# A change to a kernel

A Trainium2 kernel in Tile. Each change is traced through the code before it is run; then its result is given, and at the end why.

## The reference

~~~python
import math
import jax, jax.numpy as jnp
from jax import lax
import numpy as np
D_MODEL = 1024
BATCH = 1
SEQ = 1024
DEPTH = 2
N_A_LAYERS = DEPTH // 2
N_B_LAYERS = DEPTH - N_A_LAYERS
GLA_HEADS = 4
GLA_DK = D_MODEL // 2
GLA_DV = D_MODEL
GLA_HK = GLA_DK // GLA_HEADS
GLA_HV = GLA_DV // GLA_HEADS
GLA_GATE_RANK = 16
GLA_GATE_NORM = 16.0
GLA_CHUNK = 64
DIFF_HEADS = 8
DIFF_HD = D_MODEL // (2 * DIFF_HEADS)
DIFF_VD = 2 * DIFF_HD
DIFF_QK = DIFF_HEADS * 2 * DIFF_HD
DIFF_V = DIFF_HEADS * DIFF_VD
Q_BLOCK = 128
ROPE_THETA = 10000.0
D_FF = 2816
CONV_WIDTH = 3
EPS = 1e-6
kernel_name = 'yoco_gla_diffattn_convffn'
def rmsnorm(x, w):
    xf = x.astype(jnp.float32)
    y = xf * lax.rsqrt(jnp.mean(xf * xf, axis=-1, keepdims=True) + EPS)
    return (y * w.astype(jnp.float32)).astype(x.dtype)
def rope_tables(seq):
    pos = jnp.arange(seq, dtype=jnp.float32)
    inv = ROPE_THETA ** (-jnp.arange(0, DIFF_HD, 2, dtype=jnp.float32) / DIFF_HD)
    f = pos[:, None] * inv[None, :]
    emb = jnp.concatenate([f, f], axis=-1)
    return jnp.cos(emb), jnp.sin(emb)
def apply_rope(x, cos, sin):
    c = cos[None, :, None, None, :]
    s = sin[None, :, None, None, :]
    x1, x2 = jnp.split(x, 2, axis=-1)
    rot = jnp.concatenate([-x2, x1], axis=-1)
    return (x.astype(jnp.float32) * c + rot.astype(jnp.float32) * s).astype(x.dtype)
def gla_mix(h, w_qkvg, w_gk1, w_gk2, b_gk, onorm_w, w_o):
    B, S, _ = h.shape
    C = GLA_CHUNK
    N = S // C
    proj = h @ w_qkvg
    q, k, v, g = jnp.split(proj, [GLA_DK, 2 * GLA_DK, 2 * GLA_DK + GLA_DV], axis=-1)
    gk = jax.nn.log_sigmoid(((h @ w_gk1) @ w_gk2 + b_gk).astype(jnp.float32)) / GLA_GATE_NORM
    def heads_k(t):
        return t.astype(jnp.float32).reshape(B, N, C, GLA_HEADS, GLA_HK).transpose(0, 3, 1, 2, 4)
    q = heads_k(q) * (GLA_HK ** -0.5)
    k = heads_k(k)
    gk = heads_k(gk)
    v = v.astype(jnp.float32).reshape(B, N, C, GLA_HEADS, GLA_HV).transpose(0, 3, 1, 2, 4)
    b = jnp.cumsum(gk, axis=3)
    b_last = b[:, :, :, -1:, :]
    q_in = q * jnp.exp(b)
    k_in = k * jnp.exp(-b)
    k_end = k * jnp.exp(b_last - b)
    causal = jnp.tril(jnp.ones((C, C), dtype=bool))
    scores = jnp.einsum('bhncd,bhnjd->bhncj', q_in, k_in)
    scores = jnp.where(causal, scores, 0.0)
    o_intra = jnp.einsum('bhncj,bhnje->bhnce', scores, v)
    contrib = jnp.einsum('bhncd,bhnce->bhnde', k_end, v)
    decay = jnp.exp(b_last[:, :, :, 0, :])
    def step(state, inp):
        d, c = inp
        return d[..., None] * state + c, state
    init = jnp.zeros((B, GLA_HEADS, GLA_HK, GLA_HV), jnp.float32)
    _, s_prev = lax.scan(step, init, (jnp.moveaxis(decay, 2, 0), jnp.moveaxis(contrib, 2, 0)))
    s_prev = jnp.moveaxis(s_prev, 0, 2)
    o_inter = jnp.einsum('bhncd,bhnde->bhnce', q_in, s_prev)
    o = (o_intra + o_inter).transpose(0, 2, 3, 1, 4).reshape(B, S, GLA_HEADS, GLA_HV)
    o = rmsnorm(o.astype(h.dtype), onorm_w).reshape(B, S, GLA_DV)
    o = o * jax.nn.silu(g)
    return o @ w_o
def shared_kv(h, kv_norm_w, w_kv, cos, sin):
    B, S, _ = h.shape
    kv = rmsnorm(h, kv_norm_w) @ w_kv
    k, v = jnp.split(kv, [DIFF_QK], axis=-1)
    k = apply_rope(k.reshape(B, S, DIFF_HEADS, 2, DIFF_HD), cos, sin)
    v = v.reshape(B, S, DIFF_HEADS, DIFF_VD)
    return k, v
def diff_attn(h, k_sh, v_sh, w_q, lam_p, subln_w, w_o, lam_init, cos, sin):
    B, S, _ = h.shape
    q = apply_rope((h @ w_q).reshape(B, S, DIFF_HEADS, 2, DIFF_HD), cos, sin)
    lp = lam_p.astype(jnp.float32)
    lam = jnp.exp(jnp.sum(lp[0] * lp[1])) - jnp.exp(jnp.sum(lp[2] * lp[3])) + lam_init
    nqb = S // Q_BLOCK
    qb = jnp.moveaxis(q.reshape(B, nqb, Q_BLOCK, DIFF_HEADS, 2, DIFF_HD), 1, 0)
    kpos = jnp.arange(S)
    scale = DIFF_HD ** -0.5
    def block(args):
        qblk, i = args
        s = jnp.einsum('bqhcd,bkhcd->bhcqk', qblk, k_sh).astype(jnp.float32) * scale
        qpos = i * Q_BLOCK + jnp.arange(Q_BLOCK)
        mask = kpos[None, :] <= qpos[:, None]
        s = jnp.where(mask[None, None, None], s, -jnp.inf)
        p = jax.nn.softmax(s, axis=-1)
        a = p[:, :, 0] - lam * p[:, :, 1]
        return jnp.einsum('bhqk,bkhe->bqhe', a.astype(v_sh.dtype), v_sh)
    o = lax.map(block, (qb, jnp.arange(nqb)))
    o = jnp.moveaxis(o, 0, 1).reshape(B, S, DIFF_HEADS, DIFF_VD)
    o = rmsnorm(o, subln_w) * (1.0 - lam_init)
    return o.reshape(B, S, DIFF_V) @ w_o
def conv_ffn(h, w_in, conv_w, conv_b, w_out):
    S = h.shape[1]
    u = h @ w_in
    up = jnp.pad(u, ((0, 0), (CONV_WIDTH - 1, 0), (0, 0)))
    c = sum(up[:, j:j + S, :] * conv_w[j] for j in range(CONV_WIDTH)) + conv_b
    a, g = jnp.split(c, 2, axis=-1)
    return (jax.nn.silu(g) * a) @ w_out
def setup_inputs(seed: int = 0) -> dict:
    key = jax.random.key(seed)
    ks = jax.random.split(key, 24)
    def nrm(k, shape, scale):
        return jax.random.normal(k, shape, jnp.float32) * scale
    def gain(k, shape):
        return 1.0 + 0.02 * jax.random.normal(k, shape, jnp.float32)
    D = D_MODEL
    return {
        'x': nrm(ks[0], (BATCH, SEQ, D), 1.0),
        'attn_norm_w': gain(ks[1], (DEPTH, D)),
        'ffn_norm_w': gain(ks[2], (DEPTH, D)),
        'gla_w_qkvg': nrm(ks[3], (N_A_LAYERS, D, 2 * GLA_DK + 2 * GLA_DV), D ** -0.5),
        'gla_w_gk1': nrm(ks[4], (N_A_LAYERS, D, GLA_GATE_RANK), D ** -0.5),
        'gla_w_gk2': nrm(ks[5], (N_A_LAYERS, GLA_GATE_RANK, GLA_DK), GLA_GATE_RANK ** -0.5),
        'gla_b_gk': nrm(ks[6], (N_A_LAYERS, GLA_DK), 0.1),
        'gla_onorm_w': gain(ks[7], (N_A_LAYERS, GLA_HV)),
        'gla_w_o': nrm(ks[8], (N_A_LAYERS, GLA_DV, D), GLA_DV ** -0.5),
        'kv_norm_w': gain(ks[9], (D,)),
        'w_kv': nrm(ks[10], (D, DIFF_QK + DIFF_V), D ** -0.5),
        'diff_w_q': nrm(ks[11], (N_B_LAYERS, D, DIFF_QK), D ** -0.5),
        'diff_lambda': nrm(ks[12], (N_B_LAYERS, 4, DIFF_HD), 0.1),
        'diff_subln_w': gain(ks[13], (N_B_LAYERS, DIFF_VD)),
        'diff_w_o': nrm(ks[14], (N_B_LAYERS, DIFF_V, D), DIFF_V ** -0.5),
        'ffn_w_in': nrm(ks[15], (DEPTH, D, 2 * D_FF), D ** -0.5),
        'ffn_conv_w': nrm(ks[16], (DEPTH, CONV_WIDTH, 2 * D_FF), CONV_WIDTH ** -0.5),
        'ffn_conv_b': nrm(ks[17], (DEPTH, 2 * D_FF), 0.02),
        'ffn_w_out': nrm(ks[18], (DEPTH, D_FF, D), D_FF ** -0.5),
        'final_norm_w': gain(ks[19], (D,)),
    }
def reference(x, attn_norm_w, ffn_norm_w, gla_w_qkvg, gla_w_gk1, gla_w_gk2, gla_b_gk, gla_onorm_w, gla_w_o,
              kv_norm_w, w_kv, diff_w_q, diff_lambda, diff_subln_w, diff_w_o,
              ffn_w_in, ffn_conv_w, ffn_conv_b, ffn_w_out, final_norm_w):
    S = x.shape[1]
    cos, sin = rope_tables(S)
    h = x
    k_sh = None
    v_sh = None
    for l in range(DEPTH):
        if l == N_A_LAYERS:
            k_sh, v_sh = shared_kv(h, kv_norm_w, w_kv, cos, sin)
        a_in = rmsnorm(h, attn_norm_w[l])
        if l < N_A_LAYERS:
            h = h + gla_mix(a_in, gla_w_qkvg[l], gla_w_gk1[l], gla_w_gk2[l], gla_b_gk[l], gla_onorm_w[l], gla_w_o[l])
        else:
            j = l - N_A_LAYERS
            lam_init = 0.8 - 0.6 * math.exp(-0.3 * l)
            h = h + diff_attn(a_in, k_sh, v_sh, diff_w_q[j], diff_lambda[j], diff_subln_w[j], diff_w_o[j], lam_init, cos, sin)
        h = h + conv_ffn(rmsnorm(h, ffn_norm_w[l]), ffn_w_in[l], ffn_conv_w[l], ffn_conv_b[l], ffn_w_out[l])
    return rmsnorm(h, final_norm_w)
_drawn_inputs = setup_inputs
def setup_inputs(seed=0):
    import zlib
    import numpy as np
    out = dict(_drawn_inputs(seed))
    spreads = {}
    factors = {'ffn_norm_w': 2.716,
     'gla_onorm_w': 3.798,
     'kv_norm_w': 3.954,
     'diff_subln_w': 5.78,
     'final_norm_w': 2.83}
    for name, (base, spread) in spreads.items():
        noise = np.random.default_rng([zlib.crc32(name.encode()), seed]).standard_normal(out[name].shape)
        drawn = base * np.exp(spread * noise) if base else spread * noise
        out[name] = __import__('jax').numpy.asarray(drawn.astype(out[name].dtype))
    for name, factor in factors.items():
        out[name] = (out[name] * factor).astype(out[name].dtype)
    return out
~~~

## The kernel

This version passes the check below. Parts that the changes do not touch are left out, as marked.

~~~python
import math
from collections import deque
from contextlib import ExitStack
import concourse.bass as bass
import concourse.tile as tile
from concourse import mybir
from concourse._compat import with_exitstack
F32 = mybir.dt.float32
F32R = mybir.dt.float32r
BF16 = mybir.dt.bfloat16
AF = mybir.ActivationFunctionType
ALU = mybir.AluOpType
AX = mybir.AxisListType
P = 128
S = 1024
D = 1024
ND = D // P
NB = S // P
HALF = 512
EPS = 1e-6
GH, GK, GV, GR = 4, 128, 256, 16
AH, HD, VD = 8, 64, 128
DFF = 2816
NF = DFF // P
NSLOT = 44
T256 = 7
WIN = 6
LASTF = 4
VGP = 4
OGP = 4
LAM_INIT = 0.8 - 0.6 * math.exp(-0.3 * 1)
NEG = -3.0e38
# ... lines 33 to 59 left out
):
    nc = tc.nc
    PE, ACT, DVE, POOL = nc.tensor, nc.scalar, nc.vector, nc.gpsimd
    const = ctx.enter_context(tc.tile_pool(name="const", bufs=1))
    up = ctx.enter_context(tc.tile_pool(name="up", bufs=NSLOT))
    sm = ctx.enter_context(tc.tile_pool(name="sm", bufs=3))
    pp = ctx.enter_context(tc.tile_pool(name="pp", bufs=8, space=bass.MemoryType.PSUM))
    dram = ctx.enter_context(tc.tile_pool(name="dram", bufs=1, space=bass.MemoryType.DRAM))
    count = [0]
    def uid(s):
        count[0] += 1
        return f"{s}_{count[0]}"
    def U(name, dt=F32):
        return up.tile([P, 1026], dt, tag="u", name=uid(name))[:, 0:1024]
    def rawtile(name):
        return up.tile([P, 1024], F32, tag="raw", name=uid(name), bufs=4)
    def PS(name):
        return pp.tile([P, 512], F32, tag="p", name=uid(name))
    def H(hf):
        return slice(hf * HALF, (hf + 1) * HALF)
    def tt(eng, o, a, b, op):
        eng.tensor_tensor(out=o, in0=a, in1=b, op=op)
    def stt(eng, o, a, s, b, op0, op1):
        eng.scalar_tensor_tensor(out=o, in0=a, scalar=s, in1=b, op0=op0, op1=op1)
    def lo_of(eng, lo, x, hi, scale=1.0):
        stt(eng, lo, x, scale, hi.bitcast(F32), ALU.mult, ALU.subtract)
    ctx.enter_context(tc.manual_schedule(engines={PE.engine, ACT.engine, nc.sync.engine}))
    ACT.preload_act_table_set("natural_log_exp_and_others")
    gains_sb = const.tile([P, 6, ND], F32, name="gains_sb")
    nc.sync.dma_start(gains_sb, gains.rearrange("p (g d) -> p g d", g=6))
    ones = const.tile([P, P], F32, name="ones")
    POOL.memset(ones, 1.0)
    nhalf = const.tile([P, NB], F32, name="nhalf")
    POOL.memset(nhalf, -0.5)
    def gain(g, d):
        return gains_sb[:, g, d:d + 1]
# ... lines 96 to 103 left out
    def plan_ffn(l):
        for i in range(NF):
            plan.append((w_in[l, i], w_in[l, NF + i], "pair"))
        for hf in range(2):
            for f in range(NF):
                plan.append((w_out[l, f], None))
    plan_ffn(0)
    def plan_v(c):
        for j in range(4):
            plan.append((w_v[c * 4 + j], (G_KV, 2 * j, 2)))
# ... lines 114 to 120 left out
    plan_ffn(1)
    loaded, ready = deque(), deque()
    nxt, pair, first = [0], [], [True]
    LOADS, AHEAD, WENG = 3, 2, DVE
    def emit_load():
        src, *g = plan[nxt[0]]
        nxt[0] += 1
        raw = rawtile("raw")
        nc.sync.dma_start(raw, src)
        if g[-1] == "pair":
            raw = raw, rawtile("raw")
            nc.sync.dma_start(raw[1], g[0])
        loaded.append((raw, g[-1]))
    def emit_split(eng=None):
# ... lines 135 to 138 left out
        if not loaded:
            emit_load()
        raw, g = loaded.popleft()
        if g == "pair":
            pair.append(pieces(*raw, first[0]))
# ... lines 144 to 159 left out
    def halves(x, name, eng=None):
        t = U(name, F32R)
        ACT.activation(t[:, H(0)], x, AF.Copy)
        if eng is POOL:
            tt(POOL, t[:, H(1)], x, t[:, H(0)].bitcast(F32), ALU.subtract)
        else:
            lo_of(DVE, t[:, H(1)], x, t[:, H(0)])
        return t
# ... lines 168 to 186 left out
    def emit_piece():
        ready.append(next(pair[0]))
    def prefetch(n, eng=None):
        while len(ready) < n and (pair or loaded or nxt[0] < len(plan)):
            emit_split(eng)
        while nxt[0] < len(plan) and (not loaded if plan[nxt[0]][-1] == "pair" else
                                      len(loaded) + len(ready) < max(n, LOADS)):
            emit_load()
    def take():
        prefetch(1)
        r = ready.popleft()
        prefetch(AHEAD)
        return r
    def proj_half(w, X, hf, ps=None, ks=range(ND)):
        wh, wl = (t.rearrange("p (k n) -> p k n", k=ND) for t in w)
        o = PS("pf") if ps is None else ps
        for k in ks:
            xh, xl = X[k]
            PE.matmul(o, wh[:, k], xh[:, H(hf)], start=(k == 0), stop=False)
            PE.matmul(o, wl[:, k], xh[:, H(hf)], start=False, stop=False)
            PE.matmul(o, wh[:, k], xl[:, H(hf)], start=False, stop=(k == ND - 1))
        return o
    def proj_F(w, X):
        return [proj_half(w, X, hf) for hf in range(2)]
    def rsqrt_small(y, ssq_ps, n, width, eps=None):
        m = sm.tile([P, NB], F32, tag="rs_m", name=uid("rs_m"))[:, 0:width]
        t = sm.tile([P, NB], F32, tag="rs_t", name=uid("rs_t"))[:, 0:width]
        y0 = sm.tile([P, NB], F32, tag="rs_y", name=uid("rs_y"))[:, 0:width]
# ... lines 215 to 221 left out
        DVE.tensor_scalar(out=t, in0=t, scalar1=-0.5, scalar2=1.5, op0=ALU.mult, op1=ALU.add)
        tt(DVE, y, y0, t, ALU.mult)
    def bcast_rows(col8, hf):
        ps = PS("rb")
        for b in range(4):
            c = col8[:, 4 * hf + b:4 * hf + b + 1]
            PE.matmul(ps[:, b * P:(b + 1) * P], c.broadcast_to([P, P]), ident, start=True, stop=True)
        return ps
    def split(x, scale=1.0, eng=DVE):
        xh = U("xh", F32R)
        xl = U("xl", F32R)
        ACT.activation(xh, x, AF.Copy, scale=scale)
        if eng is POOL:
            tt(POOL, xl, x, xh.bitcast(F32), ALU.subtract)
        else:
            lo_of(DVE, xl, x, xh, scale)
        return xh, xl
    class Norm:
        pool_adds = ND - 1
        def __init__(self, g=None, want_split=True):
            self.X, self.n, self.g, self.want = [], 0, g, want_split
        def add(self, x):
            d = self.n
            self.n += 1
            if self.want:
                self.X.append(split(x, scale=1.0 if self.g is None else gain(self.g, d)))
            if d == 0:
                self.acc = U("ssq")
                ACT.activation(self.acc, x, AF.Square)
            else:
                sq = U("sq")
                ACT.activation(sq, x, AF.Square)
                tt(POOL if d < self.pool_adds else DVE, self.acc, self.acc, sq, ALU.add)
        def finish1(self):
            st = PS("st")
            for b in range(NB):
                PE.matmul(st[:, b:b + 1], self.acc[:, b * P:(b + 1) * P], ones[:, 0:1], start=True, stop=True)
            self.rtok = sm.tile([P, NB], F32, tag="rtok", name=uid("rtok"), bufs=2)
            rsqrt_small(self.rtok, st[:, 0:NB], D, NB)
        def finish2(self):
            self.rbc = U("rbc")
            for hf in range(2):
                DVE.tensor_copy(self.rbc[:, H(hf)], bcast_rows(self.rtok, hf))
    class Wide(Norm):
        pool_adds = ND // 2
        def __init__(self, g, hs):
            super().__init__(g, False)
            self.hs, self.xs, self.f = hs, [], {q: [] for q in ("11", "21", "22", "t1", "t2", "t3", "t4")}
# ... lines 270 to 293 left out
    class Late:
        def __init__(self, g=None):
            self.g, self.X = g, []
            self.acc = U("ssq")
            self.rtok = sm.tile([P, NB], F32, tag="rtok", name=uid("rtok"), bufs=2)
            self.rbc = U("rbc")
# ... lines 300 to 315 left out
        def finish1(self, hf):
            st = PS("st")
            for b in range(4):
                c = hf * HALF + b * P
                PE.matmul(st[:, b:b + 1], self.acc[:, c:c + P], ones[:, 0:1], start=True, stop=True)
            rsqrt_small(self.rtok[:, 4 * hf:4 * hf + 4], st[:, 0:4], D, 4)
        def finish2(self, hf):
            DVE.tensor_copy(self.rbc[:, H(hf)], bcast_rows(self.rtok, hf))
            if self.g is None:
                return
            for d in range(ND):
                o = self.X[d][:, H(hf)]
                tt(POOL if d % 3 == 2 else DVE, o, o, self.rbc[:, H(hf)], ALU.mult)
                nc.sync.dma_start(out[d][:, H(hf)], o)
    hs = [[dram.tile([P, S], F32, name=f"hs{l}_{d}") for d in range(ND)] for l in range(2)]
    md = [[dram.tile([P, 2, S], F32, name=f"md{l}_{j}") for j in range(NF // 2)] for l in range(2)]
# ... lines 332 to 338 left out
    X = nm.X
    tps = proj_F(take(), X)
    ident = const.tile([P, P], F32, name="ident")
# ... lines 342 to 347 left out
    bgk_sb = const.tile([P, GH], F32, name="bgk_sb")
# ... lines 349 to 353 left out
    def blocks(t):
        return t.rearrange("p (b t) -> p b t", t=P)
    class Decay:
        def __init__(self, hd):
            self.hd = hd
        def gate(self):
            bias = bgk_sb[:, self.hd:self.hd + 1]
            ab = U("ab")
            self.mn = U("mn")
            for hf in range(2):
                gp = PS("gp")
                PE.matmul(gp, g2h[:, self.hd * P:(self.hd + 1) * P], T[:, H(hf)], start=True, stop=True)
                ACT.activation(ab[:, H(hf)], gp, AF.Abs, bias=bias)
                DVE.tensor_scalar(out=self.mn[:, H(hf)], in0=gp, scalar1=bias, scalar2=0.0, op0=ALU.add, op1=ALU.min)
            ACT.activation(ab, ab, AF.Exp, scale=-1.0)
            ACT.activation(ab, ab, AF.Ln, bias=1.0)
            tt(POOL, self.mn, self.mn, ab, ALU.subtract)
        def scan(self):
            b = self.b = U("b")
            for n in range(NB):
                tk = slice(n * P, (n + 1) * P)
                DVE.tensor_tensor_scan(out=b[:, tk], data0=ones, data1=self.mn[:, tk], initial=0.0,
                                       op0=ALU.mult, op1=ALU.add)
            self.dm = U("dm")
            tt(POOL, blocks(self.dm), blocks(b), blocks(b)[:, :, 63:64].broadcast_to([P, NB, P]), ALU.subtract)
        def exps(self):
            self.ep = U("ep")
            ACT.activation(self.ep, self.dm, AF.Exp, scale=inv)
            ACT.activation(self.dm, self.dm, AF.Exp, scale=-inv)
            ACT.activation(self.b, self.b, AF.Exp, scale=inv)
            self.dec = sm.tile([P, NB], F32, tag="dec", name=uid("dec"), bufs=2)
            DVE.tensor_copy(self.dec, blocks(self.b)[:, :, P - 1])
    class Head:
        def __init__(self, hd):
            self.hd = hd
            self.V = [U("v"), U("v")]
            self.W = [U("wg"), U("wg")]
            self.og, self.a, self.ssq = {}, {}, {}
            self.st = None
        def q(self, hf):
            if hf == 0:
                self.w = take()
                self.qps = []
            self.qps.append(proj_half(self.w, X, hf))
        def q_out(self):
            self.qr = U("qr")
            for hf in range(2):
                tt(DVE, self.qr[:, H(hf)], self.qps[hf], nm.rbc[:, H(hf)], ALU.mult)
        def k(self, hf):
            if hf == 0:
                self.w = take()
                self.kps = []
            else:
                prefetch(VGP)
            self.kps.append(proj_half(self.w, X, hf))
        def k_out(self):
            self.km = U("kr")
            for hf in range(2):
                tt(DVE, self.km[:, H(hf)], self.kps[hf], nm.rbc[:, H(hf)], ALU.mult)
            del self.kps, self.qps, self.w
        def decayed(self, dk):
            self.dec = dk.dec
            tt(DVE, self.km, self.km, dk.dm, ALU.mult)
            self.qm = U("qm")
            stt(DVE, self.qm, self.qr, qscale, dk.ep, ALU.mult, ALU.mult)
            self.ke = U("ke")
            tt(POOL, blocks(self.ke), blocks(self.km), blocks(dk.ep)[:, :, P - 1:P].broadcast_to([P, NB, P]), ALU.mult)
            stt(DVE, self.qr, self.qr, qscale, dk.b, ALU.mult, ALU.mult)
            self.qi = self.qr
        def vg(self, n):
# ... lines 424 to 441 left out
            sg = sm.tile([P, GV], F32, tag="t256", name=uid("sg"), bufs=T256)
# ... lines 443 to 447 left out
        def scores(self, n):
# ... lines 449 to 453 left out
            sc = sm.tile([P, P], F32, tag="t128", name=uid("sc"), bufs=5)
            ACT.activation(sc, wk[:, 0:P], AF.Copy)
            POOL.affine_select(out=sc, in_=sc, pattern=[[1, P]], compare_op=ALU.is_ge, fill=0.0, base=0,
                               channel_multiplier=-1)
            ket = None
            if n < NB - 1:
                ket = sm.tile([P, P], F32, tag="t128", name=uid("ket"), bufs=5)
                DVE.tensor_copy(ket, wk[:, P:2 * P])
            self.a[n] = sc, ket, wk
        def outputs(self, n):
# ... lines 464 to 475 left out
            if n < NB - 1:
                s = sm.tile([P, GV], F32, tag="t256", name=uid("state"), bufs=T256)
# ... lines 478 to 482 left out
            if i == 0:
                self.ssq[j] = sm.tile([P, NB], F32, tag="ossq", name=uid("ossq"), bufs=2)
            junk = sm.tile([P, GV], F32, tag="t256", name=uid("junk"), bufs=T256)
# ... lines 486 to 488 left out
        def norm(self, j):
            ro = sm.tile([P, NB], F32, tag="ro", name=uid("ro"), bufs=2)
            rsqrt_small(ro[:, 0:4], self.ssq[j][:, 0:4], GV, 4)
            for i in range(4):
                w = self.W[j][:, i * GV:(i + 1) * GV]
                ACT.activation(w, w, AF.Copy, scale=ro[:, i:i + 1])
        def turn(self, j):
            og = self.og[j] = U("og")
            for e in range(2):
                tp = PS("tp")
                for i in range(4):
                    PE.transpose(tp[:, i * P:(i + 1) * P], self.W[j][:, i * GV + e * P:i * GV + (e + 1) * P], ident)
                DVE.tensor_copy(og[:, H(e)], tp)
    od = [dram.tile([P, 2, S], F32, name=f"od{i}") for i in range(GH - 1)]
    def spill(hd, head, j):
        if hd < GH - 1:
            nc.sync.dma_start(od[hd][:, :, H(j)], head.og.pop(j).rearrange("p (e t) -> p e t", e=2))
    decs = [Decay(hd) for hd in range(GH)]
    hds = [None] * GH
    def begin(hd):
        hds[hd] = Head(hd)
    side = {}
    def after(hd, u, f, *a):
        side.setdefault(12 * hd + u, []).append((f, a))
    def gate_rank():
        tf = U("tf")
        for hf in range(2):
            tt(DVE, tf[:, H(hf)], tps[hf], nm.rbc[:, H(hf)], ALU.mult)
        ACT.activation(T, tf, AF.Copy)
        lo_of(DVE, T[32:64], tf[32:64], T[32:64])
    T = U("T", F32R)
# ... lines 520 to 527 left out
        def call(name, *a, hd=hd):
            getattr(hds[hd], name)(*a)
# ... lines 530 to 544 left out
    O = []
    def og_load(k):
        t = rawtile("ogr")
        nc.sync.dma_start(t, od[k // 2][:, k % 2])
        O.append(split(t))
    for k in range(OGP):
        after(GH - 1, 12 - OGP + k, og_load, k)
    def run_side(u):
        for f, a in side.pop(u, ()):
            f(*a)
# ... lines 555 to 595 left out
    cv = const.tile([P, 2, 2 * NF, 4], F32, name="cv")
    nc.sync.dma_start(cv, conv.rearrange("p (l f c) -> p l f c", l=2, c=4))
    def ffn(l, nm, g):
        nonlocal AHEAD
        F = nm.f
# ... lines 601 to 610 left out
            elif n == 2:
                tt(DVE, g2 if i == 0 else a1, o, a1, ALU.add)
            elif n == 3:
                tt(DVE, g1, o, a2, ALU.add)
            elif n == 4:
                tt(DVE, g2, o, g1, ALU.add)
                tt(DVE, a2, o, a2, ALU.add)
            elif n == 5:
                tt(DVE, g1, o, g1, ALU.add)
                tt(POOL, ug[:, 2:2 + S], ug[:, 2:2 + S], nm.rbc, ALU.mult)
            else:
                tt(DVE, a2, o, a2, ALU.add)
                tt(POOL, ua[:, 2:2 + S], ua[:, 2:2 + S], nm.rbc, ALU.mult)
        def product(i, n):
            if n == 0:
                ut = [up.tile([P, 1026], F32, tag="u", name=uid("u")) for _ in range(2)]
                for t in ut:
                    POOL.memset(t[:, 0:2], 0.0)
                up_tiles[i] = ut
            w = take()
            o = PS("pf")
            fs = F[("11", "t2", "21", "t3", "t1", "t4", "22")[n]]
            for k in range(ND // 2):
                wh, wl = w[:, k * P:(k + 1) * P], w[:, HALF + k * P:HALF + (k + 1) * P]
                xh, xl = fs[k][:, H(0)], fs[k][:, H(1)]
                PE.matmul(o, wh, xh, start=(k == 0), stop=False)
                PE.matmul(o, wl, xh, start=False, stop=False)
                PE.matmul(o, wh, xl, start=False, stop=(k == ND // 2 - 1))
            return o
        def conv_tile(f, ut):
            c = U("c")
            ACT.activation(c, ut[:, 2:2 + S], AF.Identity, scale=cv[:, l, f, 2:3], bias=cv[:, l, f, 3:4])
            stt(DVE, c, ut[:, 1:1 + S], cv[:, l, f, 1:2], c, ALU.mult, ALU.add)
            stt(DVE, c, ut[:, 0:S], cv[:, l, f, 0:1], c, ALU.mult, ALU.add)
            return c
        ca = {}
        def conv_a(i):
            ca[i] = conv_tile(i, up_tiles[i][0])
            up_tiles[i][0] = None
        def conv_g(i):
            gt = conv_tile(NF + i, up_tiles.pop(i)[1])
            ACT.activation(gt, gt, AF.Silu)
            a = ca.pop(i)
            tt(DVE, a, a, gt, ALU.mult)
            nc.sync.dma_start(md[l][i // 2][:, i % 2], a)
        acc, mp, ws, mraw = {}, {}, {}, deque()
        def load_m(q):
            r = rawtile("mr")
            hf, j = divmod(q, NF // 2)
            nc.sync.dma_start(r.rearrange("p (a t) -> p a t", a=2), md[l][j][:, :, H(hf)])
            mraw.append(r)
        def split_m(q):
            r = mraw.popleft()
            hf, j = divmod(q, NF // 2)
            for e in range(2):
                mp[hf, 2 * j + e] = halves(r[:, H(e)], "mp")
        def unit(hf, f, d):
            if d not in acc:
                acc[d] = PS("out")
            wh, wl = ws[f]
            wd = slice(d * P, (d + 1) * P)
            mh, ml = mp[hf, f][:, H(0)], mp[hf, f][:, H(1)]
            PE.matmul(acc[d], wh[:, wd], mh, start=(f == 0), stop=False)
            PE.matmul(acc[d], wl[:, wd], mh, start=False, stop=False)
            PE.matmul(acc[d], wh[:, wd], ml, start=False, stop=(f == NF - 1))
        AHEAD = WIN
        for i in range(NF):
            for n in range(7) if i else (0, 2, 1, 3, 4, 5, 6):
                if i == NF - 1:
                    AHEAD = max(2, WIN - 1 - n)
                    if n == 4:
                        load_m(0)
                    if n == 6:
                        load_m(1)
                        split_m(0)
                mid(i, n, product(i, n))
                if i == 0 and n == 1:
                    nm.finish1()
                if i == 0 and n == 4:
                    nm.finish2()
                if i > 0 and n == 2:
                    conv_a(i - 1)
                if i > 0 and n == 3:
                    conv_g(i - 1)
        F.clear()
        sink, ht = Late(g), []
        for hf in range(2):
            for f in range(NF):
                ws[f] = take()
                q = hf * NF + f
                if q % 2 == 0:
                    if q // 2 + 2 < NF:
                        load_m(q // 2 + 2)
                    if q // 2 + 1 < NF:
                        split_m(q // 2 + 1)
                if q == 1:
                    conv_a(NF - 1)
                    conv_g(NF - 1)
                if 4 <= q < 4 + ND:
                    t = U("h")
                    nc.sync.dma_start(t, hs[l][f - 4])
                    ht.append(t)
                if hf == 1 and f == 0:
                    for d in range(4):
                        unit(1, 0, d)
                    sink.finish1(0)
                    for d in range(4, 7):
                        unit(1, 0, d)
                elif hf == 1 and f == 1:
                    for d in range(7):
                        unit(1, 1, d)
                    sink.finish2(0)
                    for e in range(2):
                        unit(1, e, 7)
                        del ws[e], mp[1, e]
                elif f < NF - LASTF:
                    for d in range(ND):
                        unit(hf, f, d)
                    del ws[f], mp[hf, f]
            for d in range(ND):
                if hf == 1 and d in (2, 4):
                    prefetch(2 + d // 2)
                for f in range(NF - LASTF, NF):
                    unit(hf, f, d)
                x = ht[d][:, H(hf)]
                tt(DVE, x, acc.pop(d), x, ALU.add)
                sink.add(d, hf, ht[d])
            for f in range(NF - LASTF, NF):
                del ws[f], mp[hf, f]
        return sink
    nkv = ffn(0, nf, None)
    first[0] = True
    AHEAD = 2
    lp = U("lp")[:, 0:4 * HD].rearrange("p (a d) -> p a d", a=4)
    nc.sync.dma_start(lp, lam_p.rearrange("p (a d) -> p a d", a=4))
    sub_sb = const.tile([P, 1], F32, name="sub_sb")
    nc.sync.dma_start(sub_sb, subln)
    maskb = const.tile([P, P], BF16, name="maskb")
    identb = const.tile([P, P], BF16, name="identb")
    DVE.tensor_copy(identb, ident)
    mraw = U("mraw")[:, 0:P]
    nc.sync.dma_start(mraw, maskb_t)
    DVE.tensor_copy(maskb, mraw)
    X = nkv.X
    ls = sm.tile([P, 2], F32, tag="ls", name="ls", bufs=1)
    lj = U("lj")[:, 0:2 * HD].rearrange("p (a d) -> p a d", a=2)
    for j in range(2):
        tt(DVE, lj[:, j], lp[:, 2 * j], lp[:, 2 * j + 1], ALU.mult)
    DVE.tensor_reduce(out=ls, in_=lj, axis=AX.X, op=ALU.add)
    le = sm.tile([P, 2], F32, tag="le", name="le", bufs=1)
    ACT.activation(le, ls, AF.Exp)
    nlam = const.tile([P, 1], F32, name="nlam")
    tt(DVE, nlam, le[:, 1:2], le[:, 0:1], ALU.subtract)
    DVE.tensor_scalar(out=nlam, in0=nlam, scalar1=-LAM_INIT, scalar2=None, op0=ALU.add)
    sub_w = const.tile([P, 1], F32, name="sub_w")
    DVE.tensor_scalar(out=sub_w, in0=sub_sb, scalar1=1.0 - LAM_INIT, scalar2=None, op0=ALU.mult)
    vd = [dram.tile([NB, P, 512], F32, name=f"vd{c}") for c in range(2)]
    kd = [dram.tile([P, S], F32, name=f"kd{i}") for i in range(AH)]
    qd = [dram.tile([P, S], F32, name=f"qd{i}") for i in range(AH)]
    def v_block(c, n, ws):
        vp = PS("vp")
        tk = slice(n * P, (n + 1) * P)
        for k in range(ND):
            xh, xl = X[k]
            wh = ws[k // 2][0][:, H(k % 2)]
            wl = ws[k // 2][1][:, H(k % 2)]
            PE.matmul(vp, xh[:, tk], wh, start=(k == 0), stop=False)
            PE.matmul(vp, xh[:, tk], wl, start=False, stop=False)
            PE.matmul(vp, xl[:, tk], wh, start=False, stop=(k == ND - 1))
        return vp
    def v_out(c, n, vp):
        vt = U("vt")[:, 0:512]
        ACT.activation(vt, vp, AF.Copy, scale=nkv.rtok[:, n:n + 1])
        nc.sync.dma_start(vd[c][n], vt)
    vws = {}
    def v_unit(c, n):
        if n == 0:
            vws[c] = [take() for _ in range(4)]
        vp = v_block(c, n, vws[c])
        if n == NB - 1:
            del vws[c]
        return vp
    pend = []
    for c in range(2):
        for n in range(NB):
            pend.append((c, n, v_unit(c, n)))
            if n >= 4:
                prefetch(n - 3 if c == 0 else 2)
            if c == 0 and n == 0:
                nkv.finish1(1)
            if c == 0 and n == 2:
                nkv.finish2(1)
            v_out(*pend.pop(0))
    del pend
    cosr = U("cosr")
    sinr = U("sinr")
    nc.sync.dma_start(cosr, cos_t)
    nc.sync.dma_start(sinr, sin_t)
    tt(POOL, cosr, cosr, nkv.rbc, ALU.mult)
    tt(POOL, sinr, sinr, nkv.rbc, ALU.mult)
    rp = {}
    def rope_unit(dst, sc, hf, part):
        if hf == 0 and part == 0:
            rp["w"] = take()
            rp["xsb"] = U("xsb")
            rp["y"] = U("y")
        xsb, y = rp["xsb"], rp["y"]
        ps = rp["ps"] = proj_half(rp["w"], X, hf, rp["ps"] if part else None, range(4 * part, 4 * part + 4))
        if part == 0:
            return
        ACT.activation(xsb[:, H(hf)], ps, AF.Copy, scale=sc)
        stt(DVE, y[:, H(hf)], ps, sc, cosr[:, H(hf)], ALU.mult, ALU.mult)
        if hf == 0:
            return
        rp.clear()
        xw = U("xw")
        for q in range(2):
            nc.sync.dma_start(xw[q * HD:(q + 1) * HD], xsb[HD - q * HD:P - q * HD])
        tt(POOL, xw, xw, sinr, ALU.mult)
        tt(DVE, y, y, xw, ALU.add)
        nc.sync.dma_start(dst, y)
    def kq_units(hh):
        return [(rope_unit, dst, sc, hf, part) for dst, sc in ((kd[hh], 1.0), (qd[hh], HD ** -0.5))
                for hf in range(2) for part in range(2)]
    class Attn:
        def __init__(self, hh):
            self.KS, self.q, self.qb = [], [], {}
            self.p, self.ah, self.al, self.sp, self.sq = {}, {}, {}, {}, {}
            self.hh, self.raw, self.vraw = hh, deque(), deque()
        def load(self, j):
            if j < 2:
                r = U("q2")
                self.q.append(r)
            else:
                r = rawtile("st")
                (self.raw if j < 4 else self.vraw).append(r)
            if j < 4:
                src = (qd, kd)[j // 2][self.hh].rearrange("(a c r) s -> c a r s", a=2, c=2)[j % 2]
                nc.sync.dma_start(r[0:HD], src)
                nc.sync.dma_start(r[HD:P], src)
            else:
                e = (self.hh % 4) * VD
                nc.sync.dma_start(r.rearrange("p (b e) -> p b e", e=VD),
                                  vd[self.hh // 4].rearrange("b p e -> p b e")[:, :, e:e + VD])
        def k_stack(self):
            r = self.raw.popleft()
            hi = U("sh", F32R)
            ACT.activation(hi, r, AF.Copy)
            lo_of(DVE, hi[HD:P], r[HD:P], hi[HD:P])
            self.KS.append(hi)
        def v_split(self):
            self.vh, self.vl = split(self.vraw.popleft(), eng=POOL)
        def q_split(self, i):
            qs = slice(i * P, (i + 1) * P)
            qh = sm.tile([P, 2 * P], F32R, tag="t256", name=uid("qh"), bufs=T256)
            ql = sm.tile([P, 2 * P], F32R, tag="t256", name=uid("ql"), bufs=T256)
            for c in range(2):
                o = slice(c * P, (c + 1) * P)
                ACT.activation(qh[:, o], self.q[c][:, qs], AF.Copy)
                tt(POOL, ql[:, o], self.q[c][:, qs], qh[:, o].bitcast(F32), ALU.subtract)
            self.qb[i] = qh, ql
        def begin(self):
            self.osb = U("osb")
            self.ss = sm.tile([P, NB], F32, tag="ss", name=uid("ss"), bufs=2)
            self.s2 = sm.tile([P, NB], F32, tag="s2", name=uid("s2"), bufs=2)
        def scores(self, i):
            L = (i + 1) * P
            qh, ql = self.qb.pop(i)
            nch = 2 if L > HALF else 1
            self.sp[i] = sps = [], []
            for c in range(2):
                for t in range(nch):
                    sp = PS("sp")
                    sps[c].append(sp)
                    l = min(L - t * HALF, HALF)
                    n = max(l, 256)
                    ks = self.KS[c][:, t * HALF:t * HALF + n]
                    diag = t == nch - 1
                    PE.matmul(sp[:, 0:n], qh[:, c * P:(c + 1) * P], ks, start=True, stop=False)
                    PE.matmul(sp[:, 0:n], ql[:, c * P:(c + 1) * P], ks, start=False, stop=not diag)
                    if diag:
                        PE.matmul(sp[:, l - P:l], identb, maskb, start=False, stop=True)
        def weights(self, i):
            L = (i + 1) * P
            sps = self.sp.pop(i)
            mx = sm.tile([P, 2, 2], F32, tag="mx", name=uid("mx"))
            sums = sm.tile([P, 2, 2], F32, tag="sums", name=uid("sums"))
            if L <= HALF:
                e = U("e")
                es = [e[:, H(0)], e[:, H(1)]]
            else:
                es = [U("e"), U("e")]
            for c in range(2):
                for t, sp in enumerate(sps[c]):
                    DVE.reduce_max(mx[:, c, t:t + 1], sp[:, 0:min(L - t * HALF, HALF)], axis=AX.X, negate=True)
                if L > HALF:
                    tt(DVE, mx[:, c, 0:1], mx[:, c, 0:1], mx[:, c, 1:2], ALU.min)
                for t, sp in enumerate(sps[c]):
                    l = min(L - t * HALF, HALF)
                    ACT.activation(es[c][:, t * HALF:t * HALF + l], sp[:, 0:l], AF.Exp, bias=mx[:, c, 0:1],
                                   accum_out=sums[:, c, t:t + 1])
            self.p[i] = es, sums
        def combine(self, i):
            L = (i + 1) * P
            es, sums = self.p[i]
            if L > HALF:
                tt(DVE, sums[:, :, 0], sums[:, :, 0], sums[:, :, 1], ALU.add)
            rc = sm.tile([P, 2], F32, tag="rc", name=uid("rc"))
            DVE.reciprocal(rc[:, 0:1], sums[:, 1, 0:1])
            stt(DVE, rc[:, 1:2], sums[:, 0, 0:1], nlam, rc[:, 0:1], ALU.mult, ALU.mult)
            stt(DVE, es[0][:, 0:L], es[1][:, 0:L], rc[:, 1:2], es[0][:, 0:L], ALU.mult, ALU.add)
            stt(DVE, self.s2[:, i:i + 1], sums[:, 0, 0:1], EPS, sums[:, 0, 0:1], ALU.mult, ALU.mult)
        def turn(self, i):
            p, j = divmod(i, 2)
            if j == 0:
                nt = (2 * p + 2 + 3) // 4
                self.ah[p] = [U("ah", F32R) for _ in range(nt)]
                self.al[p] = [U("al", F32R) for _ in range(nt)]
                c0 = ((2 * p + 1) % 4) * 256
                for t in (self.ah[p][-1], self.al[p][-1]):
                    POOL.memset(t[:, c0:c0 + P].bitcast(F32), 0.0)
            a = self.p.pop(i)[0][0]
            for t in range((i + 4) // 4):
                nbk = min(4, i + 1 - 4 * t)
                tp = PS("tp")
                for b in range(nbk):
                    kb = 4 * t + b
                    PE.transpose(tp[:, b * P:(b + 1) * P], a[:, kb * P:(kb + 1) * P], ident)
                src = tp[:, 0:nbk * P].rearrange("p (b q) -> p b q", q=P)
                dh = self.ah[p][t].rearrange("p (b q) -> p b q", q=256)[:, 0:nbk, j * P:(j + 1) * P]
                dl = self.al[p][t].rearrange("p (b q) -> p b q", q=256)[:, 0:nbk, j * P:(j + 1) * P]
                ACT.activation(dh, src, AF.Copy)
                lo_of(DVE, dl, src, dh)
        def values(self, p):
            pv = PS("pv")
            nk = 2 * p + 2
            ah, al = self.ah.pop(p), self.al.pop(p)
            for kb in range(nk):
                t, c0 = kb // 4, (kb % 4) * 256
                vs = slice(kb * VD, (kb + 1) * VD)
                PE.matmul(pv[:, 0:256], self.vh[:, vs], ah[t][:, c0:c0 + 256], start=(kb == 0), stop=False)
                PE.matmul(pv[:, 0:256], self.vl[:, vs], ah[t][:, c0:c0 + 256], start=False, stop=False)
                PE.matmul(pv[:, 0:256], self.vh[:, vs], al[t][:, c0:c0 + 256], start=False, stop=(kb == nk - 1))
            sq = sm.tile([P, 256], F32, tag="t256", name=uid("osq"), bufs=T256)
            ACT.activation(sq, pv[:, 0:256], AF.Square)
            ACT.activation(self.osb[:, p * 256:(p + 1) * 256], pv[:, 0:256], AF.Copy)
            self.sq[p] = sq
        def squares(self, p):
            st = PS("sv")
            sq = self.sq.pop(p)
            for j in range(2):
                PE.matmul(st[:, j:j + 1], sq[:, j * P:(j + 1) * P], ones[:, 0:1], start=True, stop=True)
            DVE.tensor_copy(self.ss[:, 2 * p:2 * p + 2], st[:, 0:2])
        def norm(self):
            self.ro = sm.tile([P, NB], F32, tag="ro", name=uid("ro"), bufs=2)
            rsqrt_small(self.ro, self.ss, VD, NB, self.s2)
        def finish(self):
            for hf in range(2):
                stt(DVE, self.osb[:, H(hf)], self.osb[:, H(hf)], sub_w, bcast_rows(self.ro, hf), ALU.mult, ALU.mult)
    osp = [dram.tile([P, S], F32, name=f"osp{i}") for i in range(AH - 2)]
    h, on, wdo = [], [], {}
    n1 = Wide(G_FFN1, hs[1])
    def residual(d):
        t = U("h")
        tt(DVE, t, X[d][0].bitcast(F32), X[d][1].bitcast(F32), ALU.add)
        X[d] = None
        h.append(t)
    osr = deque()
    def o_load(q):
        t = U("osr")
        nc.sync.dma_start(t, osp[q])
        osr.append(t)
    def o_split():
        on.append(split(osr.popleft()))
    def wo_unit(g, d, hf, ks=range(4)):
        if (g, d // 2) not in wdo:
            wdo[g, d // 2] = take() + ([None] * 4,)
        wh, wl, ops = wdo[g, d // 2]
        u = d % 2 * 2 + hf
        if ops[u] is None:
            ops[u] = PS("dwo")
        o = ops[u]
        sl = H(hf)
        for k in ks:
            wd = slice(k * 2 * P + d % 2 * P, k * 2 * P + d % 2 * P + P)
            a, b = on[4 * g + k]
            PE.matmul(o, wh[:, wd], a[:, sl], start=(k == 0), stop=False)
            PE.matmul(o, wl[:, wd], a[:, sl], start=False, stop=False)
            PE.matmul(o, wh[:, wd], b[:, sl], start=False, stop=(k == 3))
        if 3 not in ks:
            return
        tt(DVE, h[d][:, sl], o, h[d][:, sl], ALU.add)
        if hf == 1:
            if g == 1:
                n1.add(h[d])
                h[d] = None
            if d % 2 == 1:
                del wdo[g, d // 2]
            if d == ND - 1:
                on[4 * g:4 * g + 4] = [None] * 4
    steps = AH * NB
    AHEAD, LOADS = 1, 2
    heads = {0: Attn(0)}
    todo = {0: [(heads[0].load, 4)], 7: [(heads[0].load, 2), (heads[0].load, 3)], 10: [(heads[0].k_stack,)],
            11: [(heads[0].k_stack,), (heads[0].load, 0), (heads[0].load, 1)], 9: [(heads[0].v_split,)],
            14: [(heads[0].q_split, 0)], 15: [(heads[0].q_split, 1)]}
    for j, (f, *args) in enumerate(kq_units(0) + kq_units(1)):
        f(*args)
        for e, *x in todo.get(j, ()):
            e(*x)
    WENG = POOL
    fill = {s: [] for s in range(-2, steps)}
    def spread(units, s0, s1):
        n = s1 - s0 + 1
        for s in range(n):
            fill[s0 + s] += units[len(units) * s // n:len(units) * (s + 1) // n]
    spread([u for a in range(2, AH) for u in kq_units(a)], -2, 49)
    spread([(residual, d) for d in range(ND)], 50, 53)
    spread([(o_load, q) for q in range(4)], 50, 51)
    spread([(o_split,) for q in range(4)], 52, 53)
    spread([(o_load, q) for q in (4, 5)], steps - 4, steps - 3)
    spread([(wo_unit, 0, d, hf) for d in range(ND) for hf in range(2)], 54, steps - 1)
    for s in range(-2, steps + 5):
        a, i = divmod(s + 2, NB)
        if a < AH:
            hd = heads[a]
            if i == 0:
                hd.begin()
            hd.scores(i)
        b, j = divmod(s - 1, NB)
        if 0 <= s - 1 < steps and j % 2 == 1:
            heads[b].values(j // 2)
        b, j = divmod(s, NB)
        if 0 <= s < steps:
            heads[b].turn(j)
        if 0 <= s + 1 < steps:
            heads[(s + 1) // NB].combine((s + 1) % NB)
        if a < AH:
            hd.weights(i)
            if i == 1 and a > 0:
                hd.v_split()
            if i < NB - 2:
                hd.q_split(i + 2)
            if a + 1 < AH:
                if i == 3:
                    heads[a + 1] = Attn(a + 1)
                    heads[a + 1].load(2)
                    heads[a + 1].load(3)
                if i == 4:
                    heads[a + 1].load(0)
                    heads[a + 1].load(1)
                if i in (5, 6):
                    heads[a + 1].k_stack()
                if i >= 6:
                    heads[a + 1].q_split(i - 6)
                if i == 7:
                    heads[a + 1].load(4)
        for f, *args in fill.pop(s, ()):
            f(*args)
        if 0 <= s - 2 < steps:
            b, j = divmod(s - 2, NB)
            if j % 2 == 1:
                heads[b].squares(j // 2)
            if j == NB - 1:
                heads[b].norm()
        if 0 <= s - 4 < steps:
            b, j = divmod(s - 4, NB)
            if j == NB - 1:
                hd = heads.pop(b)
                hd.finish()
                if b < AH - 2:
                    nc.sync.dma_start(osp[b], hd.osb)
                elif b == AH - 2:
                    last = [split(hd.osb, eng=POOL)]
                else:
                    last.append(split(hd.osb))
        if s == steps - 1:
            AHEAD, LOADS, WENG = 2, 3, DVE
            o_split()
            o_split()
            on.append(last[0])
        if s >= steps:
            for hf in range(2):
                if s < steps + 2:
                    wo_unit(1, s - steps, hf, range(3))
    on.append(last[1])
    for d in range(ND):
        for hf in range(2):
            wo_unit(1, d, hf, range(3 if d < 2 else 0, 4))
    fin = ffn(1, n1, G_FINAL)
    fin.finish1(1)
    fin.finish2(1)
def _layout(inputs):
    import numpy as np
    f = {k: np.asarray(v) for k, v in inputs.items()}
    a = {}
    c = np.ascontiguousarray
    a["xT"] = c(f["x"][0].T.reshape(ND, P, S))
    def pd(v):
        return v.reshape(-1, P).T
    a["gains"] = c(np.concatenate([pd(f["attn_norm_w"][0]), pd(f["ffn_norm_w"][0]), pd(f["ffn_norm_w"][1]),
                                   pd(f["kv_norm_w"]), pd(f["attn_norm_w"][1]), pd(f["final_norm_w"])], axis=1))
    def kt(w, k0=0, nk=ND):
        return w.reshape(ND, P, -1)[k0:k0 + nk].transpose(1, 0, 2).reshape(P, -1)
    g1 = f["gla_w_gk1"][0]
    pad = np.zeros((D, P), np.float32)
    for r in (0, 32, 64):
        pad[:, r:r + GR] = g1
    a["gk1"] = c(kt(pad))
    g2 = f["gla_w_gk2"][0]
    pad = np.zeros((P, GH * GK), np.float32)
    for r in (0, 32, 64):
        pad[r:r + GR] = g2
    a["gk2"] = c(pad)
    a["bgk"] = c(f["gla_b_gk"][0].reshape(GH, P).T)
    a["onorm"] = c(np.broadcast_to(f["gla_onorm_w"][0][None], (P, GV)))
    w = f["gla_w_qkvg"][0]
    ch = []
    for hd in range(GH):
        ch.append(kt(w[:, hd * GK:(hd + 1) * GK]))
        ch.append(kt(w[:, 512 + hd * GK:512 + (hd + 1) * GK]))
        vg = np.concatenate([w[:, 1024 + hd * GV:1024 + (hd + 1) * GV], w[:, 2048 + hd * GV:2048 + (hd + 1) * GV]], axis=1)
        for j in range(4):
            ch.append(kt(vg, 2 * j, 2))
    a["w_gla"] = c(np.stack(ch))
    def cols(w):
        return c(np.stack([kt(w[:, i * P:(i + 1) * P]) for i in range(w.shape[1] // P)]))
    a["w_go"] = cols(f["gla_w_o"][0])
    a["w_in"] = c(np.stack([cols(f["ffn_w_in"][l]) for l in range(2)]))
    cw = np.concatenate([f["ffn_conv_w"], f["ffn_conv_b"][:, None]], axis=1)
    a["conv"] = c(cw.reshape(2, 4, 2 * NF, P).transpose(3, 0, 2, 1).reshape(P, -1))
    a["w_out"] = c(f["ffn_w_out"].reshape(2, NF, P, D))
    wkv = f["w_kv"]
    a["w_v"] = c(np.stack([kt(wkv[:, 1024 + g * 512:1024 + (g + 1) * 512], 2 * j, 2) for g in range(2) for j in range(4)]))
    def rope_cols(w):
        return cols(w.reshape(D, AH, 2, 2, HD // 2).transpose(0, 1, 3, 2, 4).reshape(D, D))
    a["w_k"] = rope_cols(wkv[:, :1024])
    a["w_q"] = rope_cols(f["diff_w_q"][0])
    a["lam_p"] = c(np.broadcast_to(f["diff_lambda"][0].reshape(1, -1), (P, 4 * HD)))
    a["subln"] = c(f["diff_subln_w"][0][:, None])
    a["w_do"] = c(f["diff_w_o"][0].reshape(2, 4, P, ND // 2, 2 * P).transpose(0, 3, 2, 1, 4).reshape(ND, P, D))
    freq = (10000.0 ** (-np.arange(0, HD, 2, dtype=np.float64) / HD)).astype(np.float32)
    ang = (np.arange(S, dtype=np.float32)[None, :] * freq[:, None]).astype(np.float64)
    co = np.cos(ang).astype(np.float32)
    si = np.sin(ang).astype(np.float32)
    a["cos_t"] = c(np.concatenate([co, co, co, co]))
    a["sin_t"] = c(np.concatenate([-si, -si, si, si]))
    a["ident_t"] = np.eye(P, dtype=np.float32)
    a["maskb_t"] = np.where(np.arange(P)[None, :] > np.arange(P)[:, None], np.float32(NEG), np.float32(0)).astype(np.float32)
    return a
_INS = ["xT", "gains", "gk1", "gk2", "bgk", "onorm", "w_gla", "w_go", "w_in", "conv", "w_out", "w_v", "w_k", "w_q",
        "lam_p", "subln", "w_do", "cos_t", "sin_t", "ident_t", "maskb_t"]
def kernel(**inputs):
    import numpy as np
    import concourse.bacc as _bacc
    from concourse.bass_utils import run_bass_kernel_spmd as _run
    a = _layout(inputs)
    nc = _bacc.Bacc("TRN2", target_bir_lowering=False, num_devices=1)
    arrays, args = {}, []
    for name in _INS:
        arrays[f"in_{name}"] = a[name]
        args.append(nc.dram_tensor(f"in_{name}", a[name].shape, mybir.dt.from_np(a[name].dtype),
                                   kind="ExternalInput").ap())
    args.append(nc.dram_tensor("out_0", (ND, P, S), F32, kind="ExternalOutput").ap())
    with tile.TileContext(nc) as tc:
        trunk(tc, *args)
    r = _run(nc, [arrays], core_ids=[0])
    o = np.asarray(r.results[0]["out_0"])
    return np.ascontiguousarray(o.reshape(D, S).T)[None]
~~~

## The check

Each version is built for the chip and then run in the instruction-level simulator with its race detector on. The run must end, and the outputs must be finite and agree with the reference within bounds. A version can fail by a data race, a semaphore race, a deadlock, NaN or inf, wrong values, a read of memory that it has not written, or a refusal by the build. The simulator fills memory that was never written with NaN and refuses most reads of bytes that still belong to an earlier tile. Tile gives a tile its slot at its first write; tiles of one tag take their slots in the order in which the code first writes them, while other ready work may be reordered; a deadlock over slots is found when the kernel is built. The race detector takes semaphore waits and drains, with what follows from them, as order. Queue order serves between TensorE's matmuls and transposes, except in the row-tile case below; on another engine it does not order a compute instruction's write after an earlier compute instruction's read, whatever the distance. It also counts as data races, when nothing orders them, two engines on one PSUM bank and 32-partition quadrant, reads included; two matmuls from different row tiles of one tiling mode into one bank and quadrant; and two Pool instructions in which different Q7 cores both read or both write the same 16 partitions, the cores being counted from each operand's start partition. A wait on an engine's compute instruction covers its earlier compute instructions. Most reads of SBUF or PSUM bytes last written under another tensor's name are refused, padding included.

## Change 1, to the kernel above

~~~diff
--- before.py
+++ after.py
@@ -808,8 +808,15 @@
     nc.sync.dma_start(sinr, sin_t)
     tt(POOL, cosr, cosr, nkv.rbc, ALU.mult)
     tt(POOL, sinr, sinr, nkv.rbc, ALU.mult)
-    rp = {}
+    rp, tails = {}, deque()
+    def rope_end():
+        while tails:
+            dst, y, xw = tails.popleft()
+            tt(POOL, xw, xw, sinr, ALU.mult)
+            tt(DVE, y, y, xw, ALU.add)
+            nc.sync.dma_start(dst, y)
     def rope_unit(dst, sc, hf, part):
+        rope_end()
         if hf == 0 and part == 0:
             rp["w"] = take()
             rp["xsb"] = U("xsb")
@@ -826,9 +833,7 @@
         xw = U("xw")
         for q in range(2):
             nc.sync.dma_start(xw[q * HD:(q + 1) * HD], xsb[HD - q * HD:P - q * HD])
-        tt(POOL, xw, xw, sinr, ALU.mult)
-        tt(DVE, y, y, xw, ALU.add)
-        nc.sync.dma_start(dst, y)
+        tails.append((dst, y, xw))
     def kq_units(hh):
         return [(rope_unit, dst, sc, hf, part) for dst, sc in ((kd[hh], 1.0), (qd[hh], HD ** -0.5))
                 for hf in range(2) for part in range(2)]
@@ -1011,8 +1016,8 @@
     steps = AH * NB
     AHEAD, LOADS = 1, 2
     heads = {0: Attn(0)}
-    todo = {0: [(heads[0].load, 4)], 7: [(heads[0].load, 2), (heads[0].load, 3)], 10: [(heads[0].k_stack,)],
-            11: [(heads[0].k_stack,), (heads[0].load, 0), (heads[0].load, 1)], 9: [(heads[0].v_split,)],
+    todo = {0: [(heads[0].load, 4)], 6: [(heads[0].load, 2), (heads[0].load, 3)], 8: [(heads[0].k_stack,)],
+            9: [(heads[0].k_stack,), (heads[0].v_split,)], 10: [(heads[0].load, 0), (heads[0].load, 1)],
             14: [(heads[0].q_split, 0)], 15: [(heads[0].q_split, 1)]}
     for j, (f, *args) in enumerate(kq_units(0) + kq_units(1)):
         f(*args)
@@ -1025,6 +1030,7 @@
         for s in range(n):
             fill[s0 + s] += units[len(units) * s // n:len(units) * (s + 1) // n]
     spread([u for a in range(2, AH) for u in kq_units(a)], -2, 49)
+    fill[49].append((rope_end,))
     spread([(residual, d) for d in range(ND)], 50, 53)
     spread([(o_load, q) for q in range(4)], 50, 51)
     spread([(o_split,) for q in range(4)], 52, 53)
@@ -1056,7 +1062,7 @@
                     heads[a + 1] = Attn(a + 1)
                     heads[a + 1].load(2)
                     heads[a + 1].load(3)
-                if i == 4:
+                if i == 5:
                     heads[a + 1].load(0)
                     heads[a + 1].load(1)
                 if i in (5, 6):
~~~

### Trace

1. The hunks in order.
 - Hunk 1 adds `tails` and `rope_end` (POOL multiply of `xw`, DVE add into `y`, sync store to `dst`), and makes every `rope_unit` call it first.
 - Hunk 2 replaces those three operations by `tails.append((dst, y, xw))`. Tag "u" tiles and DRAM tiles `kd`/`qd` are touched.
 - Hunk 3 moves head 0's prologue items: K loads from 7 to 6, `k_stack` from 10 and 11 to 8 and 9, q loads from 11 to 10. `v_split` stays at 9, now behind a `k_stack`. Tags "raw" and "u".
 - Hunk 4 appends `rope_end` to `fill[49]`.
 - Hunk 5 moves the next head's `load(0)` and `load(1)` from `i == 4` to `i == 5`.

2. The deferred tail, operands first. `tt(POOL, xw, xw, sinr, ALU.mult)` and `tt(DVE, y, y, xw, ALU.add)` are the removed lines with the same SBUF tiles, so engine and memory are still legal and no PSUM operand goes to POOL. `rope_end` binds `dst, y, xw` from the deque, so the names are those of the tiles that `rope_unit` wrote: `y` by the two `stt(DVE, y[:, H(hf)], ...)`, `xw` by two DMAs covering partitions 0-63 and 64-127. Both are full before the append. Semaphores come from Tile's dependency tracking on the same accesses: DMA write of `xw`, POOL multiply, DVE add, DMA store.

3. Could the next unit overwrite `rp["y"]` before the tail uses it? `rp.clear()` drops the dictionary entry, while the deque holds the tile. The next unit calls `rope_end()` before `rp["y"] = U("y")`. The deque therefore never has more than one entry, and the old tile's last access is written ahead of the new tile's first write.

4. Prologue, by hand. Units 0-3 make `kd[0]`, 4-7 `qd[0]`, 8-11 `kd[1]`, 12-15 `qd[1]`.
 - The `kd[0]` tail is appended in unit 3 and stored at the start of unit 4. `load(2)` and `load(3)` follow unit 6, so they read written DRAM.
 - The `qd[0]` tail is appended in unit 7 and stored at the start of unit 8. `load(0)` and `load(1)` follow unit 10. Leaving K loads at 7 would also have worked; q loads need only unit 8.
 - `k_stack` at 8 and 9 pops `raw` tiles loaded at 6. `v_split` at 9 pops the tile loaded at 0. `q_split` 0 and 1 at 14 and 15 read q tiles loaded at 10.
 - The `qd[1]` tail of unit 15 stays pending into the main loop.

5. Tag "raw", 4 slots. After the take in unit 4 with `AHEAD, LOADS = 1, 2`, one piece is ready and one is loaded, so one raw tile is held by weights and one by V. The K loads at 6 bring it to 4. The take in unit 8 first emits a split, which frees the weight's raw tile, and then one load, again 4. The `k_stack` calls now come earlier than before and release two sooner. The sync queue's wait for a slot always points to a split written earlier, so no cycle forms. The body of `emit_split` is partly left out, yet its `loaded.popleft()` is printed.

6. Main loop: is each DRAM tile stored before its read? There are 48 units over 52 steps, with s' = s+2, and before step s' exactly 48*s'//52 units have been written. Loads inside a step come before its fill. Head a's K tail is stored by unit 8(a-2)+4, its q tail by unit 8(a-2)+8.
 - Head 1: `qd[1]` is stored by unit 0, which runs at s'=1; the q loads come at s'=5. `kd[1]` was stored in prologue unit 12.
 - Head 2: K loads at s'=11, 10 units done, unit 4 needed. q loads at s'=13, 12 done, unit 8 needed.
 - Head 4: K at s'=27, 24 done, unit 20 needed; q at s'=29, 26 done, unit 24 needed.
 - Head 5: q at s'=37, 34 done, unit 32 needed.
 - Head 6: K at s'=43, 39 done, unit 36 needed; q at s'=45, 41 done, so unit 40 is the last one done, and it is the one needed. At `i == 4` only 40 would be done and the read would have preceded the store; hunk 5 removes exactly that.
 - Head 7: K at s'=51, 47 done, unit 44 needed; q at s'=53.

7. Head 7's q tail has no next unit. Unit 47 falls in the slice [47:48] at s'=51, which is s=49. `fill[49].append((rope_end,))` comes after the `spread` call that fills it, so the order is unit 47, then `rope_end`. The loop `for f, *args in fill.pop(s, ())` calls it with no arguments, which fits its signature. The store precedes the q loads at s'=53.

8. Does moving q loads to `i == 5` starve a reader? Within that step the current head runs `q_split(7)` before the loads; the next head's `q_split(0)` comes at `i == 6` and `q_split(1)` at `i == 7`. The `load` calls remain in order 0, 1, so `self.q` keeps its indices. `k_stack` at 5 and 6 uses the K raws of `i == 3` and is untouched.

9. Tag "u", 44 slots: do longer-lived `y` and `xw` cause a slot deadlock? With a tail pending, the rope side holds the ready weight pair plus `y` and `xw`, 4 tiles. In mid-pair it holds `rp["w"]`, the ready pair, `xsb` and `y`, 6 tiles, and that state was already present. Since 48 units drift over 52 steps, the mid-pair state already meets the attention phases in turn. The q loads moving after the current head's last `q_split` take two tiles off at `i == 4`. Around units 3 and 7 the prologue has only head 0's few tiles beside the 16 of `X`. The growth is small, and no wait points to a release written later.

10. Races: the q and K loads read DRAM tiles that one store fills, and Tile orders them by the completion semaphore. The Trainium skill's DMA page says that a shared queue does not order a DMA that reads an earlier one's bytes and that the completion wait does; Tile emits that wait because the store is traced first, as steps 4 and 6 show. `rope_end`'s POOL multiply reads `xw` and `sinr` over all 128 partitions from partition 0, so each core works on its own 16 partitions. Arithmetic and its order within a tile are the same, so values do not change.

11. Weighing. No fault has been found. The riskiest new access is head 6's read of `qd[6]` at s'=45, closed by `if i == 5:` together with the `rope_end()` at the top of unit 40. Slot pressure on "u" is the remaining uncertainty, since the exact total is not formed. The forecast is that the version will build, run and agree with the reference.

Verdict before the run: it passes the check (chance of passing: 93 in 100).

### Result

The version passed the check.

## Why change 1 passed

A near version produced NaN or inf:

~~~text
NonfiniteError: qd6_8456 has 65536 nan elements, 100%
~~~

From that version to this one:

~~~diff
--- before.py
+++ after.py
@@ -1063,5 +1063,5 @@
                     heads[a + 1].load(2)
                     heads[a + 1].load(3)
-                if i == 4:
+                if i == 5:
                     heads[a + 1].load(0)
                     heads[a + 1].load(1)
~~~

The tightest place is head 6's read of `qd[6]`. The rope tail is now deferred: `tails.append((dst, y, xw))` postpones the store of `dst` until the next `rope_unit` calls `rope_end()`. The q units of head 6 are 36 to 39 of the spread, so the store is written at the start of unit 40. With 48 units over 52 steps, `48*s'//52` units are written before step s' = s+2. At `i == 5`, s' is 45 and 41 units (0 to 40) are done, so the store comes first. At `i == 4`, s' is 44 and only 40 units (0 to 39) are done. Unit 40 sits in that step's own fill, after the loads.

The near version differs only in that line. Its message names `qd6` with 65536 NaN elements, 100%. That is 64 rows by 1024, the size of one `src` half read by `load`, taken from a DRAM tile not yet written. Tile orders a read only after writes the code has already traced, so no semaphore could repair it.

Head 5 at `i == 4` would have 33 units done and need unit 32, and head 7's last tail is flushed by `fill[49].append((rope_end,))`. By count, only head 6 breaks. The rule comes from the code; the message confirms it.

On a chip. No chip run of this version is shown, and a pass in the simulator leaves that open.

The trace in hindsight. The forecast was right. Step 6 decided it: it named head 6's q load at s'=45 with 41 units done, and said that at `i == 4` "only 40 would be done". The near version's message bears this out. The recounts for heads 1, 2, 4, 5, 6 and 7 all hold, as does step 7's slice for unit 47. One detail of step 9 is false: around units 3 and 7 head 0 holds no tile of tag "u" yet, since its V and K loads use `rawtile`, while `cosr` and `sinr` are live beside the 16 of `X` and go unnamed; this does not change the forecast. Step 9's "no wait points to a release written later" was asserted from a small growth and not counted. The pass settles that doubt for the build's slot check. Step 5 leaned in part on `emit_split`, whose body is partly left out.

To carry over. When a store is deferred to the next unit of an interleaved schedule, recount for every head that the flushing unit is written before the step that loads the data, and check that the last unit has a flush of its own.
